# A change to a kernel

A Trainium2 kernel in raw Bass. Each change is traced through the code before it is run; then its result is given, and at the end why.

## The inputs

From the reference program:

~~~python
D_MODEL = 1024
BATCH = 1
SEQ = 256
DEPTH = 2
GRID_W = 64
CTX_LEN = 256
HEAD_DIM = 64
ATTN_HEADS = 8
KV_HEADS = 2
Q_PER_KV = ATTN_HEADS // KV_HEADS
ATTN_WIDTH = ATTN_HEADS * HEAD_DIM
KV_WIDTH = KV_HEADS * HEAD_DIM
WINDOW = 128
BLOCK = 128
FOURIER_GROUPS = 4
FOURIER_GROUP_DIM = 64
FOURIER_WIDTH = FOURIER_GROUPS * FOURIER_GROUP_DIM
CONV_GROUPS = 4
CONV_WIDTH = 256
CONV_TAPS = 3
MIX_WIDTH = ATTN_WIDTH + FOURIER_WIDTH + CONV_WIDTH
PROJ_SIZES = (ATTN_WIDTH, KV_WIDTH, KV_WIDTH, ATTN_WIDTH,
              FOURIER_WIDTH, FOURIER_WIDTH,
              CONV_WIDTH, CONV_WIDTH, CONV_WIDTH, CONV_WIDTH)
PROJ_WIDTH = 2 * ATTN_WIDTH + 2 * KV_WIDTH + 2 * FOURIER_WIDTH + 4 * CONV_WIDTH
ROPE_FREQS = HEAD_DIM // 4
ROPE_BASE = 10000.0
NORM_EPS = 1e-6
N_EVEN = (DEPTH + 1) // 2
N_ODD = DEPTH // 2
N_MOD = 9
D_FF = 2816
EPS = 1e-6
DA_HEADS = 4
DA_HD = 64
DA_VD = 2 * DA_HD
ML_HEADS = 4
ML_QK = 64
ML_V = 128
ML_CONV = 3
GLA_HEADS = 4
GLA_K = 128
CHUNK = 64
def setup_inputs(seed=0):
    out = dict(first_inputs(seed))
    for name, value in second_inputs(seed + 1).items():
        if name != "x":
            out[name + "_2"] = value
    return out
def setup_inputs(seed=0):
    import zlib
    import numpy as np
    out = dict(_drawn_inputs(seed))
    spreads = {}
    factors = {'b_mod': 3.092,
     'sink': 21.561,
     'conv_b': 8.0,
     'mlstm_conv_b_2': 3.831,
     'mlstm_norm_g_2': 3.322}
    for name, (base, spread) in spreads.items():
        noise = np.random.default_rng([zlib.crc32(name.encode()), seed]).standard_normal(out[name].shape)
        drawn = base * np.exp(spread * noise) if base else spread * noise
        out[name] = jnp.asarray(drawn.astype(out[name].dtype))
    for name, factor in factors.items():
        out[name] = (out[name] * factor).astype(out[name].dtype)
    return out
~~~

## The kernel

This version passes the check below. Parts that the changes do not touch are left out, as marked.

~~~python
import math
from contextlib import ExitStack
import numpy as np
import concourse.bass as bass
from concourse import mybir
F32 = mybir.dt.float32
U32 = mybir.dt.uint32
F32R = mybir.dt.float32r
ALU = mybir.AluOpType
ACT = mybir.ActivationFunctionType
AX = mybir.AxisListType
P = 128
D = 1024
KC = D // P
SEQ = 256
CTX = 256
NT = SEQ + CTX
TT = NT // P
DEPTH = 2
EPS = 1e-6
BANK = 512
# ... lines 22 to 31 left out
GLA_HEADS = 4
CHUNK = 64
LAM_INIT = 0.8 - 0.6 * math.exp(-0.3 * 0)
# ... lines 35 to 40 stand in the diff
NEG = -1.0e30
# ... lines 42 to 47 stand in the diff
    pos = np.stack([t // 64, t % 64]).astype(np.float32)
    rope = np.zeros((P, 2, SEQ), np.float32)
    for p in range(P):
        axis, half, f = (p % 64) // 32, (p % 32) // 16, p % 16
        ang = (pos[axis] * inv[f]).astype(np.float32)
        rope[p, 0] = np.cos(ang)
        rope[p, 1] = np.sin(ang) * (-1.0 if half == 0 else 1.0)
# ... lines 55 to 68 left out
    for tile in range(2):
        s = tile * P + np.arange(P)[:, None]
        tq = np.arange(SEQ)[None, :]
        m[:, 0, tile] = np.where(tq >= s, 0, NEG)
        m[:, 1, tile] = np.where(tq <= s, 0, NEG)
    c["mmask"] = m.reshape(P, 4 * SEQ)
    s, tq = np.arange(P)[:, None], np.arange(P)[None, :]
    same = s // CHUNK == tq // CHUNK
    c["gmask"] = np.stack([(tq >= s) & same, (tq <= s) & same], 1).astype(np.float32).reshape(P, 2 * P)
    r = np.ones((P, 2, SEQ), np.float32)
# ... lines 79 to 89 stand in the diff
_at = 0
for _n, _a in CONST.items():
    CONST_COLS[_n] = (_at, _a.shape[1])
    _at += _a.shape[1]
CONST_W = _at
class Phase:
    def __init__(self, kind, rises, **kw):
        self.kind, self.rises, self.kw, self.start = kind, rises, kw, {}
    def at(self, name, k=0):
        return self.start.get(name, 0) + k
def gemm_rises(n, per, evac, fed, sumsq):
    r = {"unit_done": n * per, "w_hi": n * per - (0 if fed else LEAD)}
    r["w_ready"] = r["w_hi"]
    for j in range(4):
        r[f"bank_free{j}"] = len(range(j // 2, n, 2)) if evac == "tok" else len(range(j, n, 4))
    if evac == "swiglu":
        r["g_hi_ready"] = r["g_ready"] = n // 2
    if sumsq:
        r["sq_ready"] = r["sq_used"] = n
        r["sums_clear"] = 1
    return r
def plan():
# ... lines 112 to 118 stand in the diff
        if hper:
            host = dict(queue[0])
            segs = hper * (n // 4)
            queue[0]["seg0"] += segs
            if queue[0]["seg0"] == queue[0]["segs"]:
                queue.pop(0)
# ... lines 125 to 135 stand in the diff
            r["normed"] = KC * (nt // SEQ)
        add("norm", r, mode=mode, nt=nt, n=n, **kw)
    def feed(after=()):
        add("feed", {"w_hi": LEAD, "w_ready": LEAD}, after=after)
    def mixsplit(nt, *after):
# ... lines 141 to 166 stand in the diff
            add("fetch", {})
            gemm(("w_in", l), 512, 2, "copy", dst=4)
            gemm(("w_in", l), 768, 16, "copy", tok=(0, nt), dst=6, fed=False, hper=2)
        tiles = TT if both else 2
        na, sets = 8 * tiles, tiles // 2
        add("mix1", {"v_T": 1, "v_sb": 1, "k_swapped": 1, "roped": 1, "gates_done": 1, "scores_ready": na, "negmax_ready": na,
                     "probs_raw": na, "probsT_done": na, "probsT_sb": na, "pv_done": na, "sink_args": tiles, "sink_exp": tiles,
                     "att_kept": tiles, "att_T": 4, "att_gated": 4, "dft1": 2 * sets, "dft1_sb": 2 * sets, "dft2": 2, "dft2_sb": 2,
# ... lines 175 to 180 stand in the diff
    add("load", {"tokens_T": 8, **{f"bank_free{b}": 1 for b in range(8)}}, which=1)
    squares(NT, "load")
    for l in range(DEPTH):
        last = l == DEPTH - 1
        modvec(1, l, (0,) if l == 0 else (0, 1, 2))
        def ffn(i, nt, hpers):
            norm("pre", nt, block=1, l=l, n=2 * i)
# ... lines 188 to 194 stand in the diff
        else:
            ffn(0, NT, (0, 0, 0, 0))
        norm("pre", NT, block=1, l=l, n=1)
        w = ("even_w_in_2", 0) if l == 0 else ("odd_w_in_2", 0)
        if l == 0:
            gemm(w, 0, 8, "copy", dst=0)
            gemm(w, 1024, 2, "tok", dst="vda")
            gemm(w, 1536, 4, "copy", dst=8)
# ... lines 203 to 227 left out
    total = {}
# ... lines 229 to 233 left out
def build_program(nc, t, const, out):
    phases, total = plan()
    seen = {}
    with ExitStack() as stack:
        def sb(name, shape, dt=F32):
            return stack.enter_context(nc.sbuf_tensor(name, shape, dt))
# ... lines 240 to 247 left out
        def over(name, base, at, shape, dt=F32):
            return nc.alloc_sbuf_tensor_at(name, shape, dt, offset=base_of[base] + 4 * at)
        resid = over("resid", "resid", 0, [P, KC, NT])
        big = over("big", "big", 0, [P, 24 * NT])
        big3 = big[:, :].rearrange("p (c n) -> p c n", n=NT)
        vtok = over("vtok", "vtok", 0, [P, TT, D])
        vda = over("vda", "vtok", 0, [P, TT, 4, P])
        vm = over("vm", "vtok", TT * 4 * P, [P, TT, 4, P + 1])
        hT = over("hT", "hT", 0, [P, KC, NT])
        mixT = over("mixT", "mixT", 0, [P, KC, NT])
# ... lines 258 to 263 stand in the diff
        g_lo = over("g_lo", "big", 12 * NT, [P, 12, NT], F32R)
        w_hi = over("w_hi", "scr", 0, [P, RING, KC, P], F32R)
        w_lo = over("w_lo", "scr", 4096, [P, RING, KC, P], F32R)
        modb = sb("modb", [P, 2, SEG])
        modr = sb("modr", [P, 2, SEG])
        cst = sb("cst", [P, CONST_W])
        rows1 = sb("rows1", [120, P])
        rows2 = sb("rows2", [47, P])
        cols1 = sb("cols1", [P, 120])
        cols2 = sb("cols2", [P, 47])
# ... lines 274 to 286 stand in the diff
        nsink = sb("nsink", [P, DEPTH * HEADS])
        dlam = sb("dlam", [P, 4 * HD])
        small = sb("small", [P, 256])
        wgate = sb("wgate", [P, KC, P])
# ... lines 291 to 297 stand in the diff
                sems[name] = stack.enter_context(nc.semaphore(name))
            return sems[name]
        def up(ins, name, times=1, by=1):
            seen[name] = seen.get(name, 0) + times * by
            return ins.then_inc(S(name), by)
# ... lines 303 to 311 stand in the diff
        dftn = C("dftn").rearrange("p (t c n) -> p t c n", t=2, c=2)
        wmask = C("wmask").rearrange("p (t k) -> p t k", t=2)
# ... lines 314 to 316 left out
        onesPP = ones[:, 0:P]
        xstage = vtok[:, :, :]
        G_PRE, G_POST, NORM_G, FINAL_G = 32, 48, 64, 112
# ... lines 320 to 327 left out
        def evacuated(eng, p):
            for b in range(8):
                if p.at(f"bank_free{b}"):
                    eng.wait_ge(S(f"bank_free{b}"), p.at(f"bank_free{b}"))
            for name in ("mod_sum0", "mod_sum1", "mod_kept"):
                if p.at(name):
                    eng.wait_ge(S(name), p.at(name))
        def turns(eng, n, step, peel=False):
            full = n // step
            if peel and n % step == 0:
                full -= 1
            if full > 1:
                with eng.Fori(0, full) as i:
                    yield i, range(step), full
            elif full == 1:
                yield 0, range(step), 1
            if n - full * step:
                yield full, range(n - full * step), 1
        def pairs(eng, segs):
            yield 0, 1
            with eng.Fori(1, segs // 2) as i:
                yield i, segs // 2 - 1
        def hosted(p, j, js):
# ... lines 351 to 381 stand in the diff
            for g in range(2):
                for d in range(2):
                    at = 3072 + 8 * g + 4 * d
                    eng.dma_start(wgate[:, :, 64 * g + 32 * d:64 * g + 32 * d + 4], evw[:, :, at:at + 4],
                                  allow_slow_non_contiguous=True).then_inc(S("consts_in"), 16)
                    eng.dma_start(gateb[32 * d:32 * d + 4, g:g + 1], t["mlstm_gate_b_2"][8 * g + 4 * d:8 * g + 4 * d + 4, :],
                                  allow_slow_non_contiguous=True).then_inc(S("consts_in"), 16)
            odw = t["odd_w_in_2"][0].rearrange("(k p) n -> p k n", p=P)
# ... lines 390 to 398 stand in the diff
                    eng.dma_start(xstage[:, 2 * i:2 * i + 2, :], t[n].rearrange("(a p) d -> p a d", p=P)).then_inc(S("tokens_in"), 16)
        def sp_segment(eng, p, i, per_turn, x):
            m = p.kw["host"] or p.kw
            blk, l = m["block"], m["l"]
            w = (t["w_mod"], t["ada_w_2"])[blk][l].rearrange("(k p) n -> p k n", p=P)
            b = (t["b_mod"], t["ada_b_2"])[blk]
            par = x % 2
            cols = bass.ds((i * per_turn + (m["seg0"] + x)) * SEG, SEG)
            before = p.at(f"mod_sum{par}") + x // 2
            if before or not isinstance(i, int):
                eng.wait_ge(S(f"mod_sum{par}"), i * (per_turn // 2) + before)
# ... lines 410 to 416 stand in the diff
            eng.wait_ge(S("normed"), p.at("normed"))
            for a in range(2):
                eng.dma_start(big3[:, 6 + 4 * a:10 + 4 * a, SEQ:NT], t["ctx_2"][a * P:(a + 1) * P, :]
                              .rearrange("p (c n) -> p c n", n=SEQ)).then_inc(S("tokens_in"), 16)
        def sp_gemm(eng, p):
# ... lines 422 to 427 stand in the diff
                    if x is not None:
# ... lines 429 to 436 stand in the diff
                        elif k["evac"] == "tok":
                            col = i * (4 * P) + (k["col0"] + (2 * j + s) * P)
                        else:
# ... lines 440 to 446 stand in the diff
                    eng.wait_ge(S("out_sb"), 2 * tile + half + 1)
                    eng.dma_start(out[tile * P:(tile + 1) * P, half * 512:half * 512 + 512],
                                  vtok[:, tile, half * 512:half * 512 + 512]).then_inc(S("out_written"), 16)
# ... lines 450 to 463 stand in the diff
            for c in range(KC):
                tiles = range(4) if which == 0 else (2, 3)
                for a in tiles:
# ... lines 467 to 470 left out
                    last = tr(ps[:, c, a * P:(a + 1) * P], tokens, ident)
                up(last, "tokens_T")
        def pe_rows(eng, p, i, per_turn, x, rounds):
            m = p.kw["host"] or p.kw
            par = x % 2
            eng.wait_ge(mod_full[par], i * (16 * per_turn) + (16 * p.at("mod_rows") + 32 * (x // 2) + 32))
            if p.at(f"mod_sum{par}") + x // 2 or not isinstance(i, int):
                eng.wait_ge(S(f"mod_sum{par}"), i * (per_turn // 2) + (p.at(f"mod_sum{par}") + x // 2))
            for k in range(KC):
                j = k % 4
                last = mm(ps[32 * j:32 * j + 32, 4 + par, 0:SEG], svec[:, m["block"], k, :], modw[:, par, k, :], start=k < 4, stop=k >= 4)
            up(last, "mod_rows", rounds)
        def pe_cols(eng, p, i, per_turn, x, rounds):
            par = x % 2
            eng.wait_ge(S(f"mod_sum{par}"), i * (per_turn // 2) + (p.at(f"mod_sum{par}") + x // 2 + 1))
            if p.at("mod_kept") + x or not isinstance(i, int):
                eng.wait_ge(S("mod_kept"), i * per_turn + (p.at("mod_kept") + x))
            for c in range(2):
# ... lines 489 to 495 stand in the diff
                for x in range(2):
                    pe_rows(eng, p, i, 2, x, rounds)
                for x in range(2):
                    pe_cols(eng, p, i, 2, x, rounds)
# ... lines 500 to 508 stand in the diff
            a, b = k["tok"]
            ks, u0, per, step, evac = k["ks"], p.at("unit_done"), k["per"], k["step"], k["evac"]
            w_part = {"hi": w_hi, "lo": w_lo}
            x_part = {"hi": h_hi, "lo": h_lo} if k["src"] == "h" else {"hi": g_hi, "lo": g_lo}
            x_ready, x_chunks = ("h_ready", KC) if k["src"] == "h" else ("g_ready", FH)
            def weights(i, u):
                eng.wait_ge(S("w_ready"), i * (step * per) + (u + 1))
# ... lines 516 to 573 left out
        def pe_store(eng, p):
            eng.wait_ge(S("normed"), p.at("normed"))
            for tile in range(2):
                for half in range(2):
                    for c in range(4):
                        last = tr(ps[:, 2 * tile + half, c * P:(c + 1) * P], hT[:, half * 4 + c, tile * P:(tile + 1) * P], ident)
# ... lines 580 to 582 left out
        def alink(ins):
            chain["act"] += 1
# ... lines 585 to 593 stand in the diff
            a = 0 if p.kw["which"] == 0 else SEQ
            for c in range(1, KC, 2):
                eng.wait_ge(S("tokens_T"), p.at("tokens_T", c + 1))
                up(act(resid[:, c, a:NT], ps[:, c, a:NT], ACT.Copy), f"bank_free{c}")
        def act_squares(eng, p):
            nt = p.kw["nt"]
            if p.kw["after"] == "load":
                eng.wait_ge(S("tokens_T"), p.at("tokens_T"))
            if p.kw["after"] == "post" or p.at("normed"):
                eng.wait_ge(S("normed"), p.at("normed") - (KC * (nt // SEQ) if p.kw["after"] == "post" else 0))
            for c in range(KC):
                if p.kw["after"] == "load":
# ... lines 606 to 608 left out
                act_square(eng, p, resid[:, c, 0:nt], 0, c, 1)
        def act_square(eng, p, src, i, j, rounds):
            if p.at("sq_used") + j >= 2:
                eng.wait_ge(S("sq_used"), i * 4 + (p.at("sq_used") + j - 1))
# ... lines 613 to 622 stand in the diff
                    eng.wait_ge(S("t_ready"), p.at("t_ready", c + 1))
                    for v in range(nt // SEQ):
                        sh = modT[m][:, p.kw["n"] * 24 + c, v:v + 1]
                        cols = slice(v * SEQ, (v + 1) * SEQ)
# ... lines 627 to 636 stand in the diff
            for s in range(LEAD):
                act_split(eng, p.at("unit_done") + s)
        def act_mixsplit(eng, p):
            for c in range(KC):
                up(act(h_hi[:, c, 0:p.kw["nt"]], mixT[:, c, 0:p.kw["nt"]], ACT.Copy), "hi_ready")
        def act_gemm(eng, p):
            k = p.kw
            a, b = k["tok"]
# ... lines 645 to 654 stand in the diff
                        up(act(sg[:, j // 2, 0:n], ps[:, j, 0:n], ACT.Silu), f"bank_free{j}", rounds)
                    elif evac == "tok":
                        eng.wait_ge(S("unit_done"), i * turn + (u0 + 2 * j + 2))
                        up(act(tok_dst(k, i, j, 0), tok_out(j, 0), ACT.Copy), f"bank_free{2 * j}", rounds)
                    elif evac == "copy" and j % 2 and not k["sumsq"]:
                        eng.wait_ge(S("unit_done"), i * turn + (u0 + j + 1))
                        up(act(gemm_dst(k, i, j, n), ps[:, j, 0:n], ACT.Copy), f"bank_free{j}", rounds)
                    if k["sumsq"]:
                        eng.wait_ge(S(f"bank_free{j}"), p.at(f"bank_free{j}") + i + 1)
                        src = big[:, :] if k["sumsq"] == "big" else resid[:, :, :].rearrange("p c n -> p (c n)")
# ... lines 665 to 667 left out
        def tok_dst(k, i, j, half):
            tiles = slice(2 * half, 2 * half + 2)
# ... lines 670 to 674 left out
        def act_store(eng, p):
            for g in (1, 3):
                eng.wait_ge(S("out_T"), g + 1)
                eng.wait_ge(S("out_sb"), g)
                up(act(vtok[:, g // 2, (g % 2) * 512:(g % 2) * 512 + 512], ps[:, g, :], ACT.Copy), "out_sb")
        V = nc.vector
        def link(ins):
            chain["dve"] += 1
            ins.then_inc(S("dve_chain"), 1)
            nc.vector.wait_ge(S("dve_chain"), chain["dve"])
        def dve_setup(eng, p):
            for z in (svec[:, :, :, :], wfbd[:, :, :], modb[:, :, :], wgate[:, :, :], gateb[:, :], wlr[:, :, :]):
# ... lines 687 to 695 stand in the diff
        def dve_load(eng, p):
            a = 0 if p.kw["which"] == 0 else SEQ
            for c in range(0, KC, 2):
                eng.wait_ge(S("tokens_T"), p.at("tokens_T", c + 1))
                up(V.tensor_copy(resid[:, c, a:NT], ps[:, c, a:NT]), f"bank_free{c}")
        def dve_rows(eng, p, i, per_turn, x, rounds):
            par = x % 2
            eng.wait_ge(S("mod_rows"), i * per_turn + (p.at("mod_rows") + x + 1))
            up(V.tensor_tensor(modr[:, par, :], ps[:, 4 + par, 0:SEG], modb[:, par, :], ALU.add), f"mod_sum{par}", rounds)
        def dve_cols(eng, p, i, per_turn, x, rounds):
            m = p.kw["host"] or p.kw
            flat = modT[2 * m["block"] + m["l"]][:, :, :].rearrange("p c v -> p (c v)")
# ... lines 708 to 714 stand in the diff
                for x in range(2):
                    dve_cols(eng, p, i, 2, x, rounds)
        def dve_modvec(eng, p):
            blk, l = p.kw["block"], p.kw["l"]
            m = 2 * blk + l
            evacuated(eng, p)
            def gcol(at):
# ... lines 722 to 729 stand in the diff
                    last = V.tensor_scalar(A[:, 2 * i + 1], T[:, 24 * i + 16:24 * i + 24, :], 1.0 if i == 1 else 0.5, None, ALU.mult)
            up(last, "mod_ready")
            eng.wait_ge(S("mod_ready"), p.at("mod_ready", 1))
# ... lines 733 to 739 stand in the diff
                m = 2 * p.kw["block"] + p.kw["l"]
            def scaled(c):
                if c >= 3:
                    eng.wait_ge(S("h_ready"), p.at("h_ready", c - 2))
                for v, cols in enumerate(halves):
                    last = V.scalar_tensor_tensor(tnorm[:, c % 3, cols], resid[:, c, cols], modA[m][:, 2 * p.kw["n"] if p.kw["block"] else 0, c, v:v + 1],
                                                  rstd[:, cols], ALU.mult, ALU.mult)
# ... lines 747 to 760 left out
            for c in range(KC):
                for v, cols in enumerate(halves):
                    if mode == "post":
                        y = big3[:, c, cols]
                        link(V.scalar_tensor_tensor(y, y, modA[m][:, 1, c, v:v + 1], rstd[:, cols], ALU.mult, ALU.mult))
                        up(V.tensor_tensor(resid[:, c, cols], resid[:, c, cols], y, ALU.add), "normed")
                    else:
                        up(V.scalar_tensor_tensor(hT[:, c, cols], resid[:, c, cols], cols1[:, FINAL_G + c:FINAL_G + c + 1],
                                                  rstd[:, cols], ALU.mult, ALU.mult), "normed")
# ... lines 770 to 776 stand in the diff
        def dve_mixsplit(eng, p):
            for c in range(KC):
                eng.wait_ge(S("hi_ready"), p.at("hi_ready", c + 1))
                x = mixT[:, c, 0:p.kw["nt"]]
                up(V.tensor_tensor(h_lo[:, c, 0:p.kw["nt"]], x, h_hi[:, c, 0:p.kw["nt"]].bitcast(F32), ALU.subtract), "h_ready")
        def dve_gemm(eng, p):
# ... lines 783 to 785 left out
            u0, per, step, evac = p.at("unit_done"), k["per"], k["step"], k["evac"]
            turn = per * step
            def evacuate(i, j, rounds):
                if evac in ("copy", "swiglu") and not k["sumsq"] and (j % 2) != (evac == "swiglu"):
                    return
                eng.wait_ge(S("unit_done"), i * turn + (u0 + j * per + per))
# ... lines 792 to 801 left out
                elif evac == "resid":
                    gate = modA[2 + k["l"]][:, :, :, :].rearrange("p s c v -> p (s c v)")
                    for v in range(n // SEQ):
                        cols = bass.ds(i * (4 * NT) + j * NT + v * SEQ, SEQ)
                        rs = resid[:, :, :].rearrange("p c n -> p (c n)")[:, cols]
                        at = (2 * k["g"] + 1) * KC * 2 + j * 2 + v
                        last = V.scalar_tensor_tensor(rs, ps[:, j, v * SEQ:(v + 1) * SEQ], gate[:, bass.ds(i * 8 + at, 1)], rs,
                                                      ALU.mult, ALU.add)
                    up(last, f"bank_free{j}", rounds)
                elif evac == "tok":
# ... lines 812 to 824 stand in the diff
        def pool_sums(eng, p, n, items, step):
            if p.at("ms_sum"):
                eng.wait_ge(S("ms_sum"), p.at("ms_sum"))
            up(nc.gpsimd.memset(sqsum[:, :], 0.0), "sums_clear")
            eng.wait_ge(S("sums_clear"), p.at("sums_clear", 1))
            for i, js, rounds in turns(eng, items, step):
                for j in js:
                    eng.wait_ge(S("sq_ready"), i * step + (p.at("sq_ready") + j + 1))
                    if p.at("sq_used") + j:
                        eng.wait_ge(S("sq_used"), i * step + (p.at("sq_used") + j))
                    up(nc.gpsimd.tensor_tensor(sqsum[:, 0:n], sqsum[:, 0:n], sq[:, j % 2, 0:n], ALU.add), "sq_used", rounds)
        def pool_squares(eng, p):
            if p.kw["after"] == "load":
                eng.wait_ge(S("tokens_T"), p.at("tokens_T"))
            pool_sums(eng, p, p.kw["nt"], KC, KC)
        def pool_gemm(eng, p):
            if p.kw["sumsq"]:
                eng.wait_ge(S("unit_done"), p.at("unit_done", 1))
# ... lines 843 to 850 left out
        def plink(ins):
            chain["pool"] += 1
            ins.then_inc(S("pool_chain"), 1)
            G.wait_ge(S("pool_chain"), chain["pool"])
        def conv3(x, y, taps, w, bias, sets, done=None):
# ... lines 856 to 860 left out
            ins = G.tensor_tensor(y[:, :, 0:SEQ - 1], y[:, :, 0:SEQ - 1], tap2[:, :, 1:SEQ], ALU.add)
# ... lines 862 to 1166 left out
        def act_even(eng, p):
# ... lines 1168 to 1215 left out
            def square_mem(h):
                eng.wait_ge(S("mem_done"), p.at("mem_done", 2 * h + 2))
                for tile in range(TT):
                    if h or tile:
                        eng.wait_ge(S("act_chain"), chain["act"])
                    chain["act"] += 1
                    act(junk, mtok[:, tile, h, :], ACT.Square, accum_out=ssq[:, 16 + 4 * tile + h:17 + 4 * tile + h]).then_inc(S("act_chain"), 1)
# ... lines 1223 to 1239 left out
            eng.wait_ge(S("act_chain"), chain["act"])
# ... lines 1241 to 1541 left out
        def run(eng, stages):
            for p in phases:
                if p.kind in stages:
                    stages[p.kind](eng, p)
        @block.gpsimd
        def _(eng):
            run(eng, {"squares": pool_squares, "gemm": pool_gemm, "mix1": pool_mix1, "even": pool_even})
        @block.sync
        def _(eng):
# ... lines 1551 to 1557 stand in the diff
            run(eng, {"setup": act_setup, "load": act_load, "squares": act_squares, "feed": act_feed, "mixsplit": act_mixsplit, "norm": act_norm, "gemm": act_gemm,
# ... lines 1559 to 1565 stand in the diff
INPUTS = ["x", "c", "ctx", "c_ctx", "w_mod", "b_mod", "g_pre", "g_post", "w_in", "w_out", "sink", "w_fourier", "conv_w",
          "conv_b", "c_2", "ctx_2", "c_ctx_2", "ada_w_2", "ada_b_2", "norm_g_2", "ffn_w_in_2", "ffn_w_out_2",
          "even_w_in_2", "even_w_out_2", "diff_lambda_2", "diff_norm_g_2", "mlstm_conv_w_2", "mlstm_conv_b_2",
          "mlstm_gate_b_2", "mlstm_norm_g_2", "odd_w_in_2", "odd_w_out_2", "gla_w_gate_2", "gla_b_gate_2",
          "gla_norm_g_2", "final_g_2"]
def dram_views(ap):
    v = dict(ap)
# ... lines 1573 to 1591 left out
def kernel(**inputs):
# ... lines 1593 to 1601 left out
    const = nc.dram_tensor("in_const", (P, CONST_W), F32, kind="ExternalInput").ap()
# ... lines 1603 to 1606 left out
~~~

## The check

Each version is built for the chip and then run in the instruction-level simulator with its race detector on. The run must end, and the outputs must be finite and agree with the reference within bounds. A version can fail by a data race, a semaphore race, a deadlock, NaN or inf, wrong values, a read of memory that it has not written, or a refusal by the build. The simulator fills memory that was never written with NaN and refuses most reads of bytes that still belong to an earlier tile.

## Change 1, to the kernel above

~~~diff
--- before.py
+++ after.py
@@ -35,6 +35,7 @@
 GLA_TAU = 16.0
 STAGE = 2
 RING = 4
+DEEP = 4
 LEAD = 2
 FH = FC // 2
 SEG = 256
@@ -42,6 +43,11 @@
 def shape_constants():
     c = {}
     c["ident"] = np.eye(P, dtype=np.float32)
+    ms = np.zeros((P, 2), np.float32)
+    for j in range(4):
+        for v in range(2):
+            ms[32 * j + v, v] = 1
+    c["modsel"] = ms
     freqs = HD // 4
     inv = np.power(np.float32(10000.0), -np.arange(freqs, dtype=np.float32) / np.float32(freqs)).astype(np.float32)
     t = np.arange(SEQ)
@@ -79,11 +85,6 @@
     r[:, 0, 0::CHUNK] = 0
     r[:, 1, CHUNK - 1::CHUNK] = 0
     c["restart"] = r.reshape(P, 2 * SEQ)
-    ms = np.zeros((P, 2), np.float32)
-    for j in range(4):
-        for v in range(2):
-            ms[32 * j + v, v] = 1
-    c["modsel"] = ms
     return c
 CONST = shape_constants()
 CONST_COLS = {}
@@ -112,7 +113,7 @@
     ph = []
     def add(kind, rises, **kw):
         ph.append(Phase(kind, rises, **kw))
-    def gemm(w, col0, n, evac, tok=(0, NT), src="h", ks=(KC,), row0=0, fed=True, sumsq=None, hper=0, **kw):
+    def gemm(w, col0, n, evac, tok=(0, NT), src="h", ks=(KC,), row0=0, fed=True, peel=False, sumsq=None, hper=0, **kw):
         per = 2 if evac == "tok" else len(ks)
         r = gemm_rises(n, per, evac, fed, sumsq)
         host = None
@@ -125,11 +126,11 @@
             assert not queue or queue[0]["seg0"] < queue[0]["segs"]
             r.update({"mod_rows": segs, "mod_cols": segs, "mod_sum0": segs // 2, "mod_sum1": segs // 2, "mod_kept": segs})
         add("gemm", r, hper=hper, host=host, w=w, col0=col0, n=n, evac=evac, tok=tok, src=src, ks=ks,
-            per=per, step=2 if evac == "tok" else 4, row0=row0, fed=fed, sumsq=sumsq, **kw)
+            per=per, step=2 if evac == "tok" else 4, row0=row0, fed=fed, peel=peel or not fed, sumsq=sumsq, **kw)
     def squares(nt, after):
         add("squares", {"sq_ready": KC, "sq_used": KC, "sums_clear": 1}, nt=nt, after=after)
     def norm(mode, nt, n=0, **kw):
-        r = {"ms_sum": 1, "rms_ready": 1, "rstd_ready": 1}
+        r = {"ms_sum": 1, "rms_ready": 1, "diag_ready": 1, "rstd_ready": 1}
         if mode == "pre":
             r.update({"t_ready": KC, "hi_ready": KC, "h_ready": KC})
         else:
@@ -141,26 +142,29 @@
         feed(after)
         add("mixsplit", {"hi_ready": KC, "h_ready": KC}, nt=nt)
     queue = [dict(block=b, l=l, seg0=0, segs=(3, 9)[b] * D // SEG) for b in range(2) for l in range(DEPTH)]
-    def mod():
-        m = queue.pop(0)
-        segs = m["segs"]
+    def mod(segs):
+        m = dict(queue[0])
+        queue[0]["seg0"] += segs
         add("mod", {"mod_rows": segs, "mod_cols": segs, "mod_sum0": segs // 2, "mod_sum1": segs // 2,
-                    "mod_kept": segs}, host=None, **m)
+                    "mod_kept": segs}, host=None, n=segs, **m)
     def modvec(block, l, parts=(0,)):
         add("modvec", {"mod_ready": 1}, block=block, l=l, parts=parts)
-    add("setup", {"rows_T": 2, "rows_sb": 2, "s_ready": 2})
+    add("setup", {"rows_T": 1, "rows_sb": 1, "s_ready": 2})
     add("load", {"tokens_T": 8, **{f"bank_free{b}": 1 for b in range(8)}}, which=0)
     squares(NT, "load")
     for l in range(DEPTH):
         both = l < DEPTH - 1
         nt = NT if both else SEQ
         if l == 0:
-            mod()
+            mod(2 * D // SEG)
             feed()
-        modvec(0, l)
+            modvec(0, l, (0,))
+            add("constants", {"rows_T": 1, "rows_sb": 1})
+        else:
+            modvec(0, l, (0, 1))
         norm("pre", NT, block=0, l=l, n=0)
         if both:
-            gemm(("w_in", l), 0, 4, "copy", dst=0)
+            gemm(("w_in", l), 0, 4, "copy", dst=0, hper=4)
             gemm(("w_in", l), 512, 18, "copy", dst=4, fed=False, hper=2)
         else:
             gemm(("w_in", l), 0, 4, "copy", tok=(0, nt), dst=0)
@@ -175,6 +179,8 @@
                      "dft3": 2, "dft3_gated": 2, "conv_done": 1}, l=l, both=both)
         mixsplit(nt, "att_gated", "conv_done")
         gemm(("w_out", l), 0, 8, "copy", tok=(0, nt), dst=0, sumsq="big", hper=2)
+        if both:
+            modvec(0, l, (1,))
         norm("post", nt, block=0, l=l)
         if both:
             squares(nt, "post")
@@ -188,7 +194,7 @@
             for half in range(2):
                 gemm(("ffn_w_in_2", l, i), half * FH * P, 2 * FH, "swiglu", tok=(0, nt), hper=hpers[2 * half])
                 gemm(("ffn_w_out_2", l, i), 0, KC, "resid", tok=(0, nt), src="g", ks=(6, 5), row0=half * FH, l=l, g=2 * i,
-                     sumsq="resid" if half else None, fed=not (last and i and half), hper=hpers[2 * half + 1])
+                     sumsq="resid" if half else None, fed=not (last and i and half), peel=i and half, hper=hpers[2 * half + 1])
         if l == 0:
             ffn(0, NT, (2, 2, 2, 0))
             modvec(1, 0, (1, 2))
@@ -258,6 +264,7 @@
         stage = over("stage", "stage", 0, [P, STAGE, KC, P])
         scr = over("scr", "scr", 0, [P, 2 * RING * KC * P])
         modw = over("modw", "modw", 0, [P, 2, KC, SEG])
+        deep = over("deep", "modw", 0, [P, DEEP, KC, P])
         h_hi = over("h_hi", "hT", 0, [P, KC, NT], F32R)
         h_lo = over("h_lo", "mixT", 0, [P, KC, NT], F32R)
         g_hi = over("g_hi", "big", 0, [P, 12, NT], F32R)
@@ -274,13 +281,15 @@
         svec = sb("svec", [P, 2, KC, 32])
         modT = [sb(f"modT{i}", [P, 24 if i < 2 else 72, 2]) for i in range(4)]
         modA = [sb(f"modA{i}", [P, 2 if i < 2 else 6, KC, 2]) for i in range(4)]
+        ps = stack.enter_context(nc.psum_tensor("ps", [P, 8, BANK], F32))
+        epsc = sb("epsc", [P, 1])
         work = vtok[:, :, :].rearrange("p a d -> p (a d)")
         sq = work[:, 0:1024].rearrange("p (s n) -> p s n", n=NT)
-        sqsum, rms, rstd = work[:, 1024:1536], work[:, 1536:2048], work[:, 2048:2560]
+        sqsum, diag = work[:, 1024:1536], work[:, 1536:2048]
         sg = work[:, 2560:3584].rearrange("p (s n) -> p s n", n=NT)
         gt = work[:, 3584:4096]
         tnorm = work[:, 2560:4096].rearrange("p (s n) -> p s n", n=NT)
-        epsc = sb("epsc", [P, 1])
+        rstd = ps[:, 7, :]
         ones = sb("ones", [P, SEQ])
         wfbd = sb("wfbd", [P, 4, P])
         sinkb = sb("sinkb", [P, DEPTH * HEADS])
@@ -291,7 +300,6 @@
         gateb = sb("gateb", [64, 2])
         wlr = sb("wlr", [P, KC, 64])
         wgla = sb("wgla", [64, GLA_HEADS * P])
-        ps = stack.enter_context(nc.psum_tensor("ps", [P, 8, BANK], F32))
         sems = {}
         def S(name):
             if name not in sems:
@@ -303,9 +311,11 @@
         def C(name):
             a, n = CONST_COLS[name]
             return cst[:, a:a + n]
-        for n in list(total) + ["consts_in", "tokens_in", "zeroed", "eps_set", "dve_chain", "act_chain", "pool_chain", "out_written"]:
+        for n in list(total) + ["consts_in", "rows_in", "tokens_in", "zeroed", "eps_set", "dve_chain", "act_chain", "pool_chain", "out_written"]:
             S(n)
         w_full = [S(f"w_full{s}") for s in range(STAGE)]
+        deep_full = [S(f"deep_full{s}") for s in range(DEEP)]
+        first_deep = next(p.at("unit_done") for p in phases if p.kind == "gemm" and p.at("mod_rows") == total["mod_rows"])
         mod_full = [S(f"mod_full{s}") for s in range(2)]
         ident = C("ident")
         ropeC, ropeS = C("rope")[:, 0:SEQ], C("rope")[:, SEQ:2 * SEQ]
@@ -351,31 +361,35 @@
             k = p.kw
             every = k["step"] // k["hper"] if k["hper"] else 0
             return j // every if every and len(js) == k["step"] and j % every == 0 else None
+        def arrival(u, i=0, turn=0):
+            if u < first_deep:
+                return stage[:, u % STAGE], w_full[u % STAGE], i * (16 * turn // STAGE) + (16 * (u // STAGE) + 16), STAGE
+            v = u - first_deep
+            return deep[:, v % DEEP], deep_full[v % DEEP], i * (16 * turn // DEEP) + (16 * (v // DEEP) + 16), DEEP
         def splits(p, i, j, rounds):
             k = p.kw
             for s in range(k["per"]):
                 x = j * k["per"] + s + LEAD
                 if rounds > 1 or k["fed"] or i * k["step"] * k["per"] + x < k["n"] * k["per"]:
                     yield x
+        def vectors(eng, rows, parts):
+            k = 0
+            for name, n in parts:
+                eng.dma_start(rows[k:k + n, :], t[name]).then_inc(S("rows_in" if rows is rows1 else "consts_in"), 16)
+                k += n
         def sp_setup(eng, p):
-            loads = 0
-            k = 0
-            for name, n in (("c", 8), ("c_ctx", 8), ("c_2", 8), ("c_ctx_2", 8), ("g_pre", 16), ("g_post", 16),
-                            ("norm_g_2", 48), ("final_g_2", 8)):
-                eng.dma_start(rows1[k:k + n, :], t[name]).then_inc(S("consts_in"), 16)
-                k += n
-                loads += 1
-            k = 0
-            for name, n in (("conv_w", 12), ("conv_b", 4), ("mlstm_conv_w_2", 12), ("mlstm_conv_b_2", 4),
-                            ("diff_norm_g_2", 1), ("mlstm_norm_g_2", 4), ("gla_norm_g_2", 2), ("gla_b_gate_2", 8)):
-                eng.dma_start(rows2[k:k + n, :], t[name]).then_inc(S("consts_in"), 16)
-                k += n
-                loads += 1
-            eng.dma_start(cst[:, :], const).then_inc(S("consts_in"), 16)
+            vectors(eng, rows1, ROWS1)
+            eng.dma_start(cst[:, 0:P + 2], const[:, 0:P + 2]).then_inc(S("rows_in"), 16)
+            eng.wait_ge(S("zeroed"), ZEROED)
+            first = next(q for q in phases if q.kind == "mod")
+            for x in range(2):
+                sp_segment(eng, first, 0, 2, x)
+        def act_loads(eng):
+            eng.dma_start(cst[:, P + 2:], const[:, P + 2:]).then_inc(S("consts_in"), 16)
+            vectors(eng, rows2, ROWS2)
             eng.dma_start(sinkb[:, :], t["sink"].partition_broadcast(P)).then_inc(S("consts_in"), 16)
             eng.dma_start(dlam[:, :], t["diff_lambda_2"].partition_broadcast(P)).then_inc(S("consts_in"), 16)
-            loads += 3
-            eng.wait_ge(S("zeroed"), 6)
+            eng.wait_ge(S("zeroed"), ZEROED)
             for g in range(2):
                 eng.dma_start(wfbd[64 * g:64 * g + 64, :, 64 * g:64 * g + 64], t["w_fourier"][g]).then_inc(S("consts_in"), 16)
             evw = t["even_w_in_2"][0].rearrange("(k p) n -> p k n", p=P)
@@ -390,9 +404,11 @@
             for d in range(2):
                 eng.dma_start(wlr[:, :, 32 * d:32 * d + 16], odw[:, :, 3072 + 16 * d:3088 + 16 * d]).then_inc(S("consts_in"), 16)
                 eng.dma_start(wgla[32 * d:32 * d + 16, :], t["gla_w_gate_2"][d]).then_inc(S("consts_in"), 16)
-            loads += 2 + 8 + 4
-            assert loads == CONST_LOADS
-        CONST_LOADS = 33
+        ROWS1 = (("c", 8), ("c_ctx", 8), ("c_2", 8), ("c_ctx_2", 8), ("g_pre", 16), ("g_post", 16), ("norm_g_2", 48), ("final_g_2", 8))
+        ROWS2 = (("conv_w", 12), ("conv_b", 4), ("mlstm_conv_w_2", 12), ("mlstm_conv_b_2", 4),
+                 ("diff_norm_g_2", 1), ("mlstm_norm_g_2", 4), ("gla_norm_g_2", 2), ("gla_b_gate_2", 8))
+        CONST_LOADS = 1 + len(ROWS2) + 2 + 2 + 8 + 4
+        ZEROED = 6
         def sp_load(eng, p):
             if p.kw["which"] == 0:
                 for i, n in enumerate(("x", "ctx")):
@@ -410,7 +426,9 @@
             eng.dma_start(modw[:, par], w[:, :, cols]).then_inc(mod_full[par], 16)
             eng.dma_start(modb[0:2, par, :], b[l:l + 1, cols].broadcast_to([2, SEG])).then_inc(mod_full[par], 16)
         def sp_mod(eng, p):
-            for i, _ in pairs(eng, p.kw["segs"]):
+            for i, _ in pairs(eng, p.kw["n"]):
+                if isinstance(i, int):
+                    continue
                 for x in range(2):
                     sp_segment(eng, p, i, 2, x)
         def sp_fetch(eng, p):
@@ -422,6 +440,8 @@
             k = p.kw
             w, ks, u0, per, step = weight(k["w"]), k["ks"], p.at("unit_done"), k["per"], k["step"]
             w3 = w.rearrange("(k p) n -> p k n", p=P)
+            if u0 == first_deep:
+                eng.wait_ge(S("mod_rows"), total["mod_rows"])
             for i, js, _ in turns(eng, k["n"], step):
                 for j in js:
                     x = hosted(p, j, js)
@@ -429,8 +449,9 @@
                         sp_segment(eng, p, i, k["hper"], x)
                     for s in range(per):
                         u = u0 + j * per + s
+                        slot, full, _, again = arrival(u)
                         if u >= STAGE:
-                            eng.wait_ge(S("w_ready"), i * (step * per) + (u - STAGE + 1))
+                            eng.wait_ge(S("w_ready"), i * (step * per) + (u - again + 1))
                         rows = slice(k["row0"], k["row0"] + KC)
                         if k["evac"] == "swiglu":
                             col = i * (2 * P) + (k["col0"] + (j // 2) * P + (j % 2) * D_FF)
@@ -440,7 +461,7 @@
                             col = i * (4 * P) + (k["col0"] + j * P)
                             first = k["row0"] + sum(ks[:s])
                             rows = slice(first, first + ks[s])
-                        eng.dma_start(stage[:, u % STAGE, 0:rows.stop - rows.start, :], w3[:, rows, bass.ds(col, P)]).then_inc(w_full[u % STAGE], 16)
+                        eng.dma_start(slot[:, 0:rows.stop - rows.start, :], w3[:, rows, bass.ds(col, P)]).then_inc(full, 16)
         def sp_store(eng, p):
             for tile in range(2):
                 for half in range(2):
@@ -450,14 +471,18 @@
             eng.wait_ge(S("out_written"), 64)
         mm, tr = nc.tensor.matmul, nc.tensor.transpose
         def pe_setup(eng, p):
+            eng.wait_ge(S("rows_in"), 16 * (len(ROWS1) + 1))
+            up(tr(ps[:, 0, 0:120], rows1[:, :], ident[0:120, 0:120]), "rows_T")
+        def pe_constants(eng, p):
             eng.wait_ge(S("consts_in"), 16 * CONST_LOADS)
-            up(tr(ps[:, 0, 0:120], rows1[:, :], ident[0:120, 0:120]), "rows_T")
+            eng.wait_ge(S("tokens_T"), p.at("tokens_T"))
+            evacuated(eng, p)
             up(tr(ps[:, 1, 0:47], rows2[:, :], ident[0:47, 0:47]), "rows_T")
         def pe_load(eng, p):
             which = p.kw["which"]
             eng.wait_ge(S("tokens_in"), 32 + 32 * which)
             if which == 0:
-                eng.wait_ge(S("rows_sb"), 2)
+                eng.wait_ge(S("rows_sb"), 1)
             else:
                 eng.wait_ge(S("normed"), p.at("normed"))
             evacuated(eng, p)
@@ -489,7 +514,7 @@
                 last = mm(ps[:, 6, 2 * c:2 * c + 2], modr[:, par, c * P:(c + 1) * P], C("modsel"), start=True, stop=True)
             up(last, "mod_cols", rounds)
         def pe_mod(eng, p):
-            segs = p.kw["segs"]
+            segs = p.kw["n"]
             eng.wait_ge(S("s_ready"), 2)
             evacuated(eng, p)
             for i, rounds in pairs(eng, segs):
@@ -500,9 +525,11 @@
         def pe_norm(eng, p):
             nt = p.kw["nt"]
             eng.wait_ge(S("sq_used"), p.at("sq_used"))
-            if p.at("rms_ready"):
-                eng.wait_ge(S("rms_ready"), p.at("rms_ready"))
-            up(mm(ps[:, 7, 0:nt], onesPP, sqsum[:, 0:nt], start=True, stop=True), "ms_sum")
+            for a in range(nt // P):
+                last = mm(ps[:, 7, a:a + 1], sqsum[:, a * P:(a + 1) * P], ones[:, 0:1], start=True, stop=True)
+            up(last, "ms_sum")
+            eng.wait_ge(S("diag_ready"), p.at("diag_ready", 1))
+            up(mm(rstd[:, 0:nt], onesPP, diag[:, 0:nt], start=True, stop=True), "rstd_ready")
         W_X = (("hi", "hi"), ("hi", "lo"), ("lo", "hi"))
         def pe_gemm(eng, p):
             k = p.kw
@@ -585,9 +612,9 @@
             ins.then_inc(S("act_chain"), 1)
             nc.scalar.wait_ge(S("act_chain"), chain["act"])
         def act_setup(eng, p):
-            eng.wait_ge(S("zeroed"), 6)
+            act_loads(eng)
             eng.wait_ge(S("eps_set"), 1)
-            eng.wait_ge(S("rows_sb"), 2)
+            eng.wait_ge(S("rows_sb"), 1)
             for blk in range(2):
                 up(act(svec[:, blk, :, 0:2], cols1[:, 16 * blk:16 * blk + 16].rearrange("p (v k) -> p k v", v=2), ACT.Silu), "s_ready")
         def act_load(eng, p):
@@ -613,10 +640,10 @@
             up(act(sq[:, j % 2, 0:src.shape[-1]], src, ACT.Square), "sq_ready", rounds)
         def act_norm(eng, p):
             nt, mode = p.kw["nt"], p.kw["mode"]
+            rms = small[:, 204:204 + nt // P]
+            act(small[:, 212:213], epsc[:, :], ACT.Sqrt)
             eng.wait_ge(S("ms_sum"), p.at("ms_sum", 1))
-            if p.at("rstd_ready"):
-                eng.wait_ge(S("rstd_ready"), p.at("rstd_ready"))
-            up(act(rms[:, 0:nt], ps[:, 7, 0:nt], ACT.Sqrt, scale=1.0 / D, bias=epsc[:, :]), "rms_ready")
+            up(act(rms, ps[:, 7, 0:nt // P], ACT.Sqrt, scale=1.0 / D, bias=epsc[:, :]), "rms_ready")
             if mode == "pre":
                 m = 2 * p.kw["block"] + p.kw["l"]
                 for c in range(KC):
@@ -627,10 +654,11 @@
                         last = act(h_hi[:, c, cols], tnorm[:, c % 3, cols], ACT.Identity, bias=sh, scale=1.0)
                     up(last, "hi_ready")
         def act_split(eng, u, i=0, turn=0, rounds=1):
-            eng.wait_ge(w_full[u % STAGE], i * (16 * turn // STAGE) + (16 * (u // STAGE) + 16))
+            slot, full, arrived, _ = arrival(u, i, turn)
+            eng.wait_ge(full, arrived)
             if u >= RING:
                 eng.wait_ge(S("unit_done"), i * turn + (u - RING + 1))
-            up(act(w_hi[:, u % RING], stage[:, u % STAGE], ACT.Copy), "w_hi", rounds)
+            up(act(w_hi[:, u % RING], slot, ACT.Copy), "w_hi", rounds)
         def act_feed(eng, p):
             for name in p.kw["after"]:
                 eng.wait_ge(S(name), p.at(name))
@@ -645,10 +673,13 @@
             n = b - a
             u0, per, step, evac = p.at("unit_done"), k["per"], k["step"], k["evac"]
             turn = per * step
-            for i, js, rounds in turns(eng, k["n"], step, peel=not k["fed"]):
+            for i, js, rounds in turns(eng, k["n"], step, peel=k["peel"]):
                 for j in js:
                     for x in splits(p, i, j, rounds):
-                        act_split(eng, u0 + x, i, turn, rounds)
+                        if rounds > 1:
+                            act_split(eng, u0 + x, i, turn, rounds)
+                        else:
+                            act_split(eng, u0 + i * turn + x)
                     if evac == "swiglu" and j % 2 == 0:
                         eng.wait_ge(S("unit_done"), i * turn + (u0 + j + 1))
                         eng.wait_ge(S(f"bank_free{j + 1}"), p.at(f"bank_free{j + 1}") + i)
@@ -687,9 +718,12 @@
                 V.memset(z, 0.0).then_inc(S("zeroed"), 1)
             V.memset(epsc[:, :], EPS).then_inc(S("eps_set"), 1)
             link(V.memset(ones[:, :], 1.0))
-            for i, (dst, n) in enumerate(((cols1, 120), (cols2, 47))):
-                eng.wait_ge(S("rows_T"), i + 1)
-                up(V.tensor_copy(dst[:, :], ps[:, i, 0:n]), "rows_sb")
+            eng.wait_ge(S("rows_T"), 1)
+            up(V.tensor_copy(cols1[:, :], ps[:, 0, 0:120]), "rows_sb")
+            eng.wait_ge(S("rows_sb"), 1)
+        def dve_constants(eng, p):
+            eng.wait_ge(S("rows_T"), 2)
+            up(V.tensor_copy(cols2[:, :], ps[:, 1, 0:47]), "rows_sb")
             eng.wait_ge(S("consts_in"), 16 * CONST_LOADS)
             eng.wait_ge(S("rows_sb"), 2)
             link(V.tensor_scalar(nsink[:, :], sinkb[:, :], -1.0, None, ALU.mult))
@@ -708,7 +742,7 @@
             eng.wait_ge(S("mod_cols"), i * per_turn + (p.at("mod_cols") + x + 1))
             up(V.tensor_copy(flat[:, bass.ds(i * (4 * per_turn) + 4 * (m["seg0"] + x), 4)], ps[:, 6, 0:4]), "mod_kept", rounds)
         def dve_mod(eng, p):
-            segs = p.kw["segs"]
+            segs = p.kw["n"]
             for i, rounds in pairs(eng, segs):
                 for x in range(2):
                     dve_rows(eng, p, i, 2, x, rounds)
@@ -722,8 +756,10 @@
                 return cols1[:, at:at + KC].unsqueeze(2).broadcast_to([P, KC, 2])
             T, A = modT[m], modA[m]
             if blk == 0:
-                V.scalar_tensor_tensor(A[:, 0], T[:, 8:16, :], 1.0, gcol(G_PRE + 8 * l), ALU.add, ALU.mult)
-                last = V.tensor_tensor(A[:, 1], T[:, 16:24, :], gcol(G_POST + 8 * l), ALU.mult)
+                if 0 in p.kw["parts"]:
+                    last = V.scalar_tensor_tensor(A[:, 0], T[:, 8:16, :], 1.0, gcol(G_PRE + 8 * l), ALU.add, ALU.mult)
+                if 1 in p.kw["parts"]:
+                    last = V.tensor_tensor(A[:, 1], T[:, 16:24, :], gcol(G_POST + 8 * l), ALU.mult)
             else:
                 for i in p.kw["parts"]:
                     V.scalar_tensor_tensor(A[:, 2 * i], T[:, 24 * i + 8:24 * i + 16, :], 1.0, gcol(NORM_G + 24 * l + 8 * i), ALU.add, ALU.mult)
@@ -733,7 +769,11 @@
         def dve_norm(eng, p):
             nt, mode = p.kw["nt"], p.kw["mode"]
             eng.wait_ge(S("rms_ready"), p.at("rms_ready", 1))
-            up(V.reciprocal(rstd[:, 0:nt], rms[:, 0:nt]), "rstd_ready")
+            tiles = nt // P
+            rms, inv = small[:, 204:204 + tiles], small[:, 208:208 + tiles]
+            link(V.reciprocal(inv, rms))
+            up(V.tensor_tensor(diag[:, 0:nt].rearrange("p (a n) -> p a n", n=P), ident.unsqueeze(1).broadcast_to([P, tiles, P]),
+                               inv.unsqueeze(2).broadcast_to([P, tiles, P]), ALU.mult), "diag_ready")
             eng.wait_ge(S("rstd_ready"), p.at("rstd_ready", 1))
             halves = [slice(v * SEQ, (v + 1) * SEQ) for v in range(nt // SEQ)]
             if mode != "final":
@@ -770,7 +810,7 @@
             eng.wait_ge(S("normed"), p.at("normed", KC * (nt // SEQ)))
         def dve_split(eng, u, i=0, turn=0, rounds=1):
             eng.wait_ge(S("w_hi"), i * turn + (u + 1))
-            up(V.tensor_tensor(w_lo[:, u % RING], stage[:, u % STAGE], w_hi[:, u % RING].bitcast(F32), ALU.subtract), "w_ready", rounds)
+            up(V.tensor_tensor(w_lo[:, u % RING], arrival(u)[0], w_hi[:, u % RING].bitcast(F32), ALU.subtract), "w_ready", rounds)
         def dve_feed(eng, p):
             for s in range(LEAD):
                 dve_split(eng, p.at("unit_done") + s)
@@ -812,13 +852,16 @@
                     up(V.tensor_copy(tok_dst(k, i, j, 1), tok_out(j, 1)), f"bank_free{2 * j + 1}", rounds)
                 else:
                     up(V.tensor_copy(gemm_dst(k, i, j, n), ps[:, j, 0:n]), f"bank_free{j}", rounds)
-            for i, js, rounds in turns(eng, k["n"], step, peel=not k["fed"]):
+            for i, js, rounds in turns(eng, k["n"], step, peel=k["peel"]):
                 for j in js:
                     seg = hosted(p, j, js)
                     if seg is not None:
                         dve_rows(eng, p, i, k["hper"], seg, rounds)
                     for x in splits(p, i, j, rounds):
-                        dve_split(eng, u0 + x, i, turn, rounds)
+                        if rounds > 1:
+                            dve_split(eng, u0 + x, i, turn, rounds)
+                        else:
+                            dve_split(eng, u0 + i * turn + x)
                     evacuate(i, j, rounds)
                     if seg is not None:
                         dve_cols(eng, p, i, k["hper"], seg, rounds)
@@ -1551,7 +1594,7 @@
             run(eng, {"setup": sp_setup, "load": sp_load, "fetch": sp_fetch, "mod": sp_mod, "gemm": sp_gemm, "store": sp_store})
         @block.tensor
         def _(eng):
-            run(eng, {"setup": pe_setup, "load": pe_load, "mod": pe_mod, "norm": pe_norm, "gemm": pe_gemm,
+            run(eng, {"setup": pe_setup, "constants": pe_constants, "load": pe_load, "mod": pe_mod, "norm": pe_norm, "gemm": pe_gemm,
                       "mix1": pe_mix1, "even": pe_even, "odd": pe_odd, "store": pe_store})
         @block.scalar
         def _(eng):
@@ -1559,7 +1602,7 @@
                       "mix1": act_mix1, "even": act_even, "odd": act_odd, "store": act_store})
         @block.vector
         def _(eng):
-            run(eng, {"setup": dve_setup, "load": dve_load, "feed": dve_feed, "mixsplit": dve_mixsplit, "mod": dve_mod, "modvec": dve_modvec, "norm": dve_norm,
+            run(eng, {"setup": dve_setup, "constants": dve_constants, "load": dve_load, "feed": dve_feed, "mixsplit": dve_mixsplit, "mod": dve_mod, "modvec": dve_modvec, "norm": dve_norm,
                       "gemm": dve_gemm, "mix1": dve_mix1, "even": dve_even, "odd": dve_odd, "store": dve_store})
     for name, n in total.items():
         assert seen.get(name, 0) == n, (name, seen.get(name, 0), n)
~~~

### Trace

1. Hunks in order.
 - `DEEP = 4`; `modsel` moves to second place in `CONST`, so columns 128:130.
 - `gemm` gains `peel`; `norm` gains `diag_ready`; `mod(segs)` takes part of a queue entry; setup rises drop to 1, and a `constants` phase takes the rest; block 0's `modvec` is split; the first gemm gets `hper=4`; the second ffn's last gemm gets `peel`.
 - `deep` overlays `modw`. `rstd` becomes `ps[:, 7, :]`; `diag` takes the old `rms` bytes.
 - Semaphores `rows_in`, `deep_full0..3`; `first_deep`; `arrival`.
 - Constant loads are split between SP and ACT; the first two mod segments issue in `sp_setup`.
 - `sp_gemm` uses `arrival`; PE setup and norm, ACT norm and splits, and DVE setup, modvec, norm and splits follow.

2. Constant counts. SP issues 8 `ROWS1` loads plus `cst[:, 0:P + 2]`: 9 DMAs, and PE waits `16 * (len(ROWS1) + 1)` = 144. ACT issues 1 + 8 + 2, then after `ZEROED` 2 + 8 + 4: 25, equal to `1 + len(ROWS2) + 2 + 2 + 8 + 4`. Every wait asks for the full sum, so no partial completion can satisfy one. The six memsets are svec, wfbd, modb, wgate, gateb and wlr, matching `ZEROED = 6`.

3. Does anything read late constants early? The first transpose uses `ident` (columns 0:128) and `pe_cols` uses `modsel` (128:130), both behind `rows_in`. `cols2` and `sinkb` are first touched by DVE after `consts_in`, in `dve_constants`. PE waits `consts_in` in `pe_constants`. DVE runs `constants` before its first norm, and PE's first gemm needs `h_ready` from that norm, so later users are behind it. The reload of PSUM bank 1 waits `tokens_T` and `evacuated`. DVE copies it out under `rows_T` 2, and the first gemm's write to bank 1 follows `h_ready`, raised by DVE afterwards. `rows_T` totals 1 + 1, `rows_sb` 1 + 1.

4. Early segments. `sp_segment(eng, first, 0, 2, x)` for x = 0, 1 fills both `modw` halves; `mod_sum` starts at 0 so no wait is due. `modb[0:2]` is written after `zeroed`. `sp_mod` skips the integer turn, then runs `Fori(1, 4)` for n = 8. Each half gets 4 pairs of DMAs: 2 x 16 x 4 = 128, which is `16 * p.at("mod_rows")` with `mod_rows` = 8 in the next phase. Closed.

5. Remaining four segments in the first gemm: `hper=4`, n = 4, so segs = 4, seg0 goes 8 to 12 and the entry pops. `hosted` has every = 1, x = j. Can SP stall against the splits? At j = 2 SP waits `mod_sum0` >= 4 + 1 before issuing weight unit 2. DVE at j = 0 issues `dve_rows` for segment 0 before its split of unit 2. PE needs only segment 0, sent at j = 0, and units 0 and 1 from the feed. At j = 3 SP waits `mod_sum1` >= 5, from DVE's j = 1, whose rows again precede the split of unit 3. The placement of PE's hosted calls is in left-out lines; printed waits show no cycle. DVE writes flat columns 4 * (8 + x), chunks 16 to 23, which `modvec(0, l, (1,))` reads later behind `mod_kept`. Part 0 needs chunks 8:16 and the norm shifts need 0:8, all from the first 8 segments.

6. Norm arithmetic. For a = 0..3, `mm(ps[:, 7, a:a + 1], sqsum[:, a * P:(a + 1) * P], ones[:, 0:1])` gives token m's sum on partition m. Each uses start=True and accumulates nothing later, so the cleared bits of the bank do not matter. ACT takes the square root into small 204:208, DVE inverts into 208:212 under `link`, and diag[p, a, n] is ident * inv. Ones times diag gives inv of token n on every partition, the former `rstd`. Shapes for nt = 256 give 2 columns.

7. Bank 7 order. PE writes sums, `ms_sum`; ACT reads, `rms_ready`; DVE, `diag_ready`; PE rewrites bank 7, `rstd_ready`; DVE reads. Is the removed `rms_ready` wait on PE replaced? The next norm's sums need `sq_used`, which needs squares of data made after the earlier norm: post squares wait `normed`, and the gemm squares follow `h_ready`. So DVE's last read of `rstd` is ordered first. For the first norm, ACT's own evacuation of bank 7 precedes its squares. Gemms use banks 0 to 3 and mod 4 to 6, so neither shares bank 7 with the DVE reads. The second load, which writes all 8 banks, waits `normed`. Legal operands: each printed DVE instruction has one tensor from PSUM, `rstd`, within the Trainium skill's PSUM page limit of one PSUM tensor input. The page's collision warning is met by these waits.

8. `diag` bytes lie in `vtok`. Later writers there follow PE's matmul through `rstd_ready` or `unit_done`. The next ACT write of rms follows `ms_sum`, hence DVE's earlier reciprocal. Any other uses of small columns 204 to 212 would stand in left-out lines. The added Sqrt reads `epsc` after `eps_set` and writes column 212, which no printed line reads.

9. Deep slots. `deep` is 4 x 8 x 128 = 4096 floats, equal to `modw`'s 2 x 8 x 256. Before its first DMA SP waits `mod_rows` at the total, so PE has finished with `modw`. A unit v uses v % 4, waits `w_ready` >= u - 3, and ACT waits 16 * (v // 4) + 16. Turns of 4 or 8 units are multiples of 4, so loop slots and counts stay right: `16 * turn // DEEP` is 16 or 32.

10. Does a lookahead split cross `first_deep` inside a register loop? Splits run 2 units ahead. Swiglu has n = 22: five full turns and a remainder of 2, whose Python turn i = 5 uses `u0 + i * turn + x`; the looped part reaches only 16 + 3 + 2 = 21, short of 22. A resid gemm has n = 8: with `peel`, turn 0 and turn 1 are both unrolled and choose the store by the absolute unit. `peel=i and half` covers only the end of the second ffn. All block 1 vectors of layer 1 are needed by `modvec(1, l, (0, 1, 2))` right after that point, so the boundary belongs there or at that resid gemm, which a swiglu remainder precedes. The exact hosting figures for that layer are left out.

11. Partial slots: resid units fill 6 or 5 of 8 chunks while ACT splits all 8. Deep's remaining chunks hold older weights, since the swiglu units before them fill all 8 chunks of each slot through `deep`; finite, and unused by the products. No unwritten read.

12. Builder counts: peeled turns raise each semaphore once per turn, so `seen` keeps its totals. `diag_ready` rises once per norm, and `rstd_ready` moves to PE with the same count. SBUF does not grow.

13. Weighing. No fault follows from the printed lines. The riskiest access is the deep store under a lookahead split, closed by `act_split(eng, u0 + i * turn + x)` with the peel, provided the unseen hosting counts place the boundary where the peel is. Next is `rstd` in bank 7, closed by PE's `sq_used` and `diag_ready` waits. The forecast is a pass.

Verdict before the run: it passes the check (chance of passing: 82 in 100).

### Result

The version passed the check.

## Why change 1 passed

A near version failed with a data race:

~~~text
RaceCondition: Single-core race (core 0)
READ(cst) without proper synchronization with prior op WRITE(cst) that updates consts_in to 16, but this READ only waited on consts_in >= 0. The prior op is SDMA packets on HWDGE queue of Activation (qActDynamicHW) engines 0,1,2,3,4,5,6,7,8,9,10,11,12,13,14,15 (#0 on engine 0).
Prior Instruction I-10184 : ACT DMACopy out=[dt.float32@cst_set+128:[[3970, 128], [1, 3842]]] in=[dt.float32@in_const_set+128:[[3970, 128], [1, 3842]]] queue=qActDynamicHW mode=Copy oob_is_err=True cce_op=AluOpType.bypass single_packet=False ant_dge_precooked=True  update:S[consts_in]+=16
[cut]
~~~

From that version to this one:

~~~diff
--- before.py
+++ after.py
@@ -44,4 +44,9 @@
     c = {}
     c["ident"] = np.eye(P, dtype=np.float32)
+    ms = np.zeros((P, 2), np.float32)
+    for j in range(4):
+        for v in range(2):
+            ms[32 * j + v, v] = 1
+    c["modsel"] = ms
     freqs = HD // 4
     inv = np.power(np.float32(10000.0), -np.arange(freqs, dtype=np.float32) / np.float32(freqs)).astype(np.float32)
@@ -81,9 +86,4 @@
     r[:, 1, CHUNK - 1::CHUNK] = 0
     c["restart"] = r.reshape(P, 2 * SEQ)
-    ms = np.zeros((P, 2), np.float32)
-    for j in range(4):
-        for v in range(2):
-            ms[32 * j + v, v] = 1
-    c["modsel"] = ms
     return c
 CONST = shape_constants()
@@ -380,5 +380,5 @@
         def sp_setup(eng, p):
             vectors(eng, rows1, ROWS1)
-            eng.dma_start(ident, const[:, 0:P]).then_inc(S("rows_in"), 16)
+            eng.dma_start(cst[:, 0:P + 2], const[:, 0:P + 2]).then_inc(S("rows_in"), 16)
             eng.wait_ge(S("zeroed"), ZEROED)
             first = next(q for q in phases if q.kind == "mod")
@@ -386,5 +386,5 @@
                 sp_segment(eng, first, 0, 2, x)
         def act_loads(eng):
-            eng.dma_start(cst[:, P:], const[:, P:]).then_inc(S("consts_in"), 16)
+            eng.dma_start(cst[:, P + 2:], const[:, P + 2:]).then_inc(S("consts_in"), 16)
             vectors(eng, rows2, ROWS2)
             eng.dma_start(sinkb[:, :], t["sink"].partition_broadcast(P)).then_inc(S("consts_in"), 16)
~~~

The change moves `eng.wait_ge(S("consts_in"), 16 * CONST_LOADS)` on PE from `pe_setup` to `pe_constants`, which runs after the first `mod` phase. In the kernel before the change that early wait covered all of `cst`. Now `pe_setup` waits only for `rows_in` at 16 × 9 = 144, yet `pe_cols`, inside that `mod` phase, reads `C("modsel")`.

The near version kept `modsel` last in `CONST`, and SP loaded only `ident` on `rows_in`. ACT's DMA `cst[:, P:]` carried the rest. I-10184 shows it: start 128, width 3842 of 3970 columns, on `consts_in`. The reported read had waited for `consts_in >= 0`. The reading instruction is cut, but the diff takes only the `modsel` columns out of ACT's load, so the read is of `modsel`; its only printed reader is the matmul of `pe_cols`.

Here `c["modsel"] = ms` stands directly after `ident`, so it occupies columns 128:130. `cst[:, 0:P + 2]` is one of the nine `rows_in` loads, and ACT's load begins at `P + 2`. PE's `rows_in` wait therefore covers both constants used before `pe_constants`.

The deciding rule is the message's: a read must be ordered behind the DMA that writes it. The Trainium skill's DMA page supports it, since only the full completion count means that the data has landed. A simulator pass settles nothing about the chip; not run there.

The trace in hindsight. The forecast was right. Step 3 decided it: it placed `modsel` in columns 128:130, behind `rows_in`, and step 2 recounted the nine loads and 144. The near run confirms that this was a real risk. Step 13 instead ranked the `deep` lookahead first; the near run says nothing about that.

The result settles, for the simulator, the doubts left by unprinted lines: the hosted PE calls in step 5, other uses of `small` columns 204 to 212 in step 8, and the layer 1 hosting figures that place the boundary in step 10. Those three rested on left-out lines.

To carry over. When a wait for one big constant load is split or moved later, list each constant read before the new wait and check that its columns lie in the part whose semaphore the reader has waited for in full.
